# A change to a kernel

A Trainium2 kernel in Tile for eight cores. Each change is traced through the code before it is run; then its result is given, and at the end why.

## The inputs

From the reference program:

~~~python
D_MODEL = 1024
BATCH = 1
SEQ = 256
DEPTH = 2
DEC_BATCH = 1
DEC_SEQ = 256
PAST_LEN = 128
HEAD_DIM = 64
N_HEADS_A = 8
N_KV_A = 2
N_HEADS_B = 8
N_KV_B = 2
WIDTH_A = N_HEADS_A * HEAD_DIM
WIDTH_B = N_HEADS_B * HEAD_DIM
KVW_A = N_KV_A * HEAD_DIM
KVW_B = N_KV_B * HEAD_DIM
MIX_WIDTH = WIDTH_A + WIDTH_B
IN_WIDTH = WIDTH_A + 2 * KVW_A + WIDTH_B + 2 * KVW_B
Q_BLOCK = 128
BAND_BLOCK = 128
WINDOW = 128
ROPE_THETA = 10000.0
GRID_W = 64
D_FF = 2816
CONV_W = 3
D_PLE = 256
NORM_EPS = 1e-5
QK_EPS = 1e-6
ALPHA = (2 * DEPTH) ** 0.25
BETA = (8 * DEPTH) ** -0.25
kernel_name = 'hymba_axial_window_sink_encoder'
F32 = jnp.float32
_drawn_inputs = setup_float32
def setup_float32(seed: int = 0) -> dict:
    key = jax.random.key(0)
    ks = jax.random.split(key, 24)
    nrm = lambda k, shp, s: jax.random.normal(k, shp, F32) * s
    return {
        'x_prompt': nrm(ks[0], (BATCH, SEQ, D_MODEL), 1.0),
        'x_sample': nrm(ks[1], (DEC_BATCH, DEC_SEQ, D_MODEL), 1.0),
        'p_prompt': nrm(ks[2], (DEPTH, BATCH, SEQ, D_PLE), 1.0),
        'p_sample': nrm(ks[3], (DEPTH, DEC_BATCH, DEC_SEQ, D_PLE), 1.0),
        'ln0_g': 1.0 + nrm(ks[4], (D_MODEL,), 0.02),
        'ln0_b': nrm(ks[5], (D_MODEL,), 0.02),
        'w_in': nrm(ks[6], (DEPTH, D_MODEL, IN_WIDTH), D_MODEL ** -0.5),
        'q_norm': 1.0 + nrm(ks[7], (DEPTH, HEAD_DIM), 0.02),
        'k_norm': 1.0 + nrm(ks[8], (DEPTH, HEAD_DIM), 0.02),
        'sink': nrm(ks[9], (DEPTH, N_HEADS_B), 1.0),
        'out_norm_a': 1.0 + nrm(ks[10], (DEPTH, WIDTH_A), 0.02),
        'out_norm_b': 1.0 + nrm(ks[11], (DEPTH, WIDTH_B), 0.02),
        'w_out': nrm(ks[12], (DEPTH, MIX_WIDTH, D_MODEL), BETA * MIX_WIDTH ** -0.5),
        'ln1_g': 1.0 + nrm(ks[13], (DEPTH, D_MODEL), 0.02),
        'ln1_b': nrm(ks[14], (DEPTH, D_MODEL), 0.02),
        'w_up': nrm(ks[15], (DEPTH, D_MODEL, 2 * D_FF), D_MODEL ** -0.5),
        'conv_w': nrm(ks[16], (DEPTH, CONV_W, D_FF), CONV_W ** -0.5),
        'conv_b': nrm(ks[17], (DEPTH, D_FF), 0.01),
        'w_down': nrm(ks[18], (DEPTH, D_FF, D_MODEL), BETA * D_FF ** -0.5),
        'ln2_g': 1.0 + nrm(ks[19], (DEPTH, D_MODEL), 0.02),
        'ln2_b': nrm(ks[20], (DEPTH, D_MODEL), 0.02),
        'w_ple': nrm(ks[21], (DEPTH, D_PLE, D_MODEL), BETA * D_PLE ** -0.5),
        'w_ple_gate': nrm(ks[22], (DEPTH, D_MODEL, D_MODEL), D_MODEL ** -0.5),
        'b_ple_gate': nrm(ks[23], (DEPTH, D_MODEL), 0.01),
    }
def setup_float32(seed=0):
    import zlib
    import numpy as np
    out = dict(_drawn_inputs(seed))
    spreads = {}
    factors = {'q_norm': 8.0,
     'k_norm': 8.0,
     'sink': 8.0,
     'out_norm_a': 6.965,
     'out_norm_b': 7.031,
     'conv_b': 8.0,
     'b_ple_gate': 8.0}
    for name, (base, spread) in spreads.items():
        noise = np.random.default_rng([zlib.crc32(name.encode()), seed]).standard_normal(out[name].shape)
        drawn = base * np.exp(spread * noise) if base else spread * noise
        out[name] = __import__('jax').numpy.asarray(drawn.astype(out[name].dtype))
    for name, factor in factors.items():
        out[name] = (out[name] * factor).astype(out[name].dtype)
    return out
def setup_inputs():
    return {k: jnp.asarray(v).astype(jnp.bfloat16) for k, v in setup_float32(0).items()}
~~~

## The kernel

This version passes the check below. Parts that the changes do not touch are left out, as marked.

~~~python
import math
import numpy as np
import ml_dtypes
from concourse import mybir, bass
F32 = mybir.dt.float32
BF = mybir.dt.bfloat16
H = mybir.dt.float16
AF = mybir.ActivationFunctionType
ALU = mybir.AluOpType
ET = mybir.EngineType
D, S, FF = 1024, 256, 2816
FC = FF // 8
ALPHA = 4.0 ** 0.25
NEG = -1e30
EPS = 1e-5
QKE = 1e-6
ALL8 = ("core_a", "core_b", "hbm")
def input_shard_spec():
    return {
        "w_in": (None, None, "core_a"),
        "conv_w": (None, None, ALL8),
        "conv_b": (None, ALL8),
        "w_down": (None, ALL8, None),
    }
def _tables():
# ... lines 26 to 32 left out
    o512 = np.full((128, 2), 1.0 / 512)
# ... lines 34 to 42 left out
    inv1 = (10000.0 ** (-np.arange(0, 64, 2, dtype=np.float32) / 64)).astype(np.float32)
    a1 = pos[:, None] * inv1[None]
    inv2 = (10000.0 ** (-np.arange(0, 32, 2, dtype=np.float32) / 32)).astype(np.float32)
    a2 = np.concatenate([np.floor(pos / 64)[:, None] * inv2[None], (pos % 64)[:, None] * inv2[None]], -1)
    rope = np.zeros((2, 128, 2, 2, 64), np.float32)
    for t, a in enumerate((a2, a1)):
# ... lines 49 to 54 left out
    for qt in range(2):
        i = qt * 128 + np.arange(128)[:, None]
        j = np.arange(S)[None]
        mask[1, :, qt] = np.where(np.abs(i - j) <= 128, 0.0, NEG)
    cols = np.zeros((2, 128, 16), np.float32)
# ... lines 60 to 64 left out
def kernel(tc, ins, outs):
    nc = tc.nc
    PE, DVE, ACT, POOL, SP = nc.tensor, nc.vector, nc.scalar, nc.gpsimd, nc.sync
    t_fix, t_typ = _tables()
    d_fix = nc.inline_tensor(t_fix, name="c_fix")
    d_typ = nc.inline_tensor(t_typ, name="c_typ")
    def mm(out, l, r, start, stop):
        return PE.matmul(out, lhsT=l, rhs=r, start=start, stop=stop)
    with tc.tile_pool(name="const", bufs=1) as cp, tc.tile_pool(name="w", bufs=1) as wp, \
            tc.tile_pool(name="exch", bufs=1) as ep, tc.tile_pool(name="act", bufs=1) as ap, \
            tc.tile_pool(name="psum", bufs=8, space=bass.MemoryType.PSUM) as pp, \
            tc.manual_schedule(engines={ET.PE, ET.DVE, ET.Activation, ET.Pool, ET.SP}):
        def ps(shape, dt=F32):
            return pp.tile(shape, dt, name="ps", tag="ps")
        def T(shape, dt, name, bufs=1, tag=None):
            return ap.tile(shape, dt, name=name, bufs=bufs, tag=tag or name)
        def F1(shape, name):
            full = ap.tile([128, 512], F32, name=name, tag="f2k", bufs=7)
            return full[0:shape[0]]
        o_all = ep.tile([128, 8, 64], H, name="o_all")
        xt_all = [ep.tile([128, 4, 8, 2, 64], H, name=f"xt_all{i}") for i in range(2)]
        acc = [ep.tile([128, 1024 if i < 3 else 512], H, name=f"acc{i}") for i in range(5)]
# ... lines 87 to 90 left out
        win = [wp.tile([128, 8, 256], BF, name=f"win{l}") for l in range(2)]
        wo_ = wp.tile([128, 8, 1024], BF, name="wo")
        wo = [wo_, wo_]
        whl = wp.tile([128, 8, 512], H, name="whl", tag="wd1")
        whi, wlo = whl[:, :, 0:256], whl[:, :, 256:512]
        wg = wp.tile([128, 8, 1024], BF, name="wg")
        wpl = wp.tile([128, 2, 1024], BF, name="wpl")
        wu = [wp.tile([128, 8, 2 * FC], BF, name="wu0"), None]
        wd = [wp.tile([128, 3, 1024], BF, name="wd0"), None]
        fix = cp.tile([128, 641], F32, name="fix")
        rows0 = cp.tile([16, 128], BF, name="rows0")
# ... lines 102 to 111 left out
        ident, *place = (cb[:, i * 128:(i + 1) * 128] for i in range(3))
        o512 = cb[:, 384:385]
        sel = cb[0:2, 386:514]
        identf, pair, _ = (fix[:, 257 + i * 128:257 + (i + 1) * 128] for i in range(3))
        chain = []
        depth = [5]
        held = [None]
        def after(i, d):
            held[0], depth[0] = i, d
        def load(out, in_):
            i = SP.dma_start(out=out, in_=in_)
            if held[0] is not None:
                tc.add_manual_dep(
# ... lines 125 to 127 left out
                )
                held[0] = None
            if len(chain) >= depth[0]:
                tc.add_manual_dep(
# ... lines 132 to 136 left out
        def kview(name, l):
            return ins[name][l].rearrange("(k p) n -> p k n", p=128)
        def load_in(l, ld):
            w = kview("w_in", l)
            for ks in (slice(0, 4), slice(4, 8)) if l == 0 else (slice(0, 8),):
                ld(win[l][:, ks, 0:128], w[:, ks, bass.ds(sub * 128, 128)])
                for j in range(2):
                    ld(win[l][:, ks, 128 + j * 64:192 + j * 64], w[:, ks, bass.ds((sub // 2) * 64 + 512 + j * 128, 64)])
        UPS = ((0, 176, 0), (0, 176, 1), (176, 176, 0), (176, 176, 1))
        def load_rows(t, name, l, r=None, n=1):
            w = kview(name, l)
            for i in (r or range(0, w.shape[1], n)):
                load(t[:, i:i + n, :], w[:, i:i + n, :])
        def load_up(l, pieces):
            if wu[l] is None:
                wu[1] = wp.tile([128, 8, 2 * FC], BF, name="wu1")
            w = kview("w_up", l)
            for c0, n, gv in pieces:
                    load(wu[l][:, :, gv * FC + c0:gv * FC + c0 + n], w[:, :, bass.ds(pid * FC + gv * FF + c0, n)])
        def load_down(l):
            if l == 1:
                wd[1] = wp.tile([128, 3, 1024], BF, name="wd1", tag="wd1")
            for k in range(3):
                n = 128 if k < 2 else 96
                load(wd[l][0:n, k, :], ins["w_down"][l][k * 128:k * 128 + n, :])
        def load_gate(l):
            load_rows(wg, "w_ple_gate", l)
            load_rows(wpl, "w_ple", l)
        def plain(out, in_):
            SP.dma_start(out=out, in_=in_)
        load_in(0, plain)
        tt = cp.tile([128, 528], F32, name="tt")
# ... lines 169 to 174 left out
        gqk = cp.tile([128, 2, 2, 64], BF, name="gqk")
        for i, nm in enumerate(("q_norm", "k_norm")):
            SP.dma_start(out=gqk[:, :, i, :], in_=ins[nm][:, :].unsqueeze(0).to_broadcast([128, 2, 64]))
        snk = cp.tile([128, 2, 2], BF, name="snk")
        SP.dma_start(out=snk[:], in_=ins["sink"][:, bass.ds(sub * 2, 2)].unsqueeze(0).to_broadcast([128, 2, 2]))
        rows = cp.tile([80, 128], BF, name="rows")
        x_own2 = T([128, 2, 512], BF, "x_own2", 7, tag="f2k")
        vb = cp.tile([128, 10, 512], BF, name="vb")
        bg = cp.tile([2, 2, 512], BF, name="bg")
        crow = cp.tile([8, FC], BF, name="crow")
        p_in2 = T([128, 2, 256], BF, "p_in2", tag="b1a")
        def load_vb(*which):
            for i, nm in which:
                for h in range(2):
                    load(vb[h * 64:(h + 1) * 64, i:i + 2, :], ins[nm][:, h * 512:(h + 1) * 512].unsqueeze(0).to_broadcast([64, 2, 512]))
        def split(t):
            return t
# ... lines 192 to 209 left out
            SP.dma_start(out=split(vb[:, i, :]), in_=ins[nm][:].rearrange("(h f) -> h f", h=2).unsqueeze(1).to_broadcast([2, 64, 512]))
        big.pop(0)()
        big.pop(0)()
        load_vb((2, "ln1_g"), (4, "ln1_b"))
        big.pop(0)()
        load_rows(wpl, "w_ple", 0, None, 2)
        load_up(0, UPS[0:1])
        nhalf = cp.tile([128, 6], F32, name="nhalf")
        DVE.memset(nhalf[:], -0.5)
        mcol = cp.tile([128, 1], BF, name="mcol")
        DVE.memset(mcol[:], 1.0 / 1024)
        identb = cp.tile([128, 128], BF, name="identb")
        DVE.tensor_copy(identb[:], ident)
        gbT = cp.tile([128, 8, 36], BF, name="gbT")
        POOL.memset(gbT[:], 0.0)
        g0 = cp.tile([128, 8], F32, name="g0")
        def ln0_cols():
            t = ps([128, 16], BF)
            PE.transpose(t[:], rows0[:], identb[0:16, 0:16])
            for i in (0, 2, 32, 34):
                DVE.tensor_copy(gbT[:, :, i:i + 2].rearrange("p k g -> p g k"), t[:].rearrange("p (g k) -> p g k", g=2))
            DVE.tensor_copy(g0[:], t[:, 0:8])
        c12h = cp.tile([36, 256], BF, name="c12h")
        gT = cp.tile([128, 80], F32, name="gT")
        tab = cp.tile([128, 2, 2, 2, 3, 64], F32, name="tab")
        gm = cp.tile([128, 2, 2, 2, 64], F32, name="gm")
        snf = cp.tile([128, 2, 2], F32, name="snf")
        ccol = cp.tile([128, 3, 8], F32, name="ccol")
        pT = cp.tile([128, 2, 128], BF, name="pT")
        nsnk = cp.tile([128, 2, 2], F32, name="nsnk")
        epsr = cp.tile([1, 131], F32, name="epsr")
        DVE.memset(epsr[:], 0.0)
        DVE.memset(epsr[:, 0:128], 1.0)
        DVE.memset(epsr[:, 129:130], EPS)
        def tables(l):
            for w in range(2):
                POOL.tensor_scalar(gm[:, l, w, 0, :], in0=gqk[:, l, w, :], scalar1=1.0, scalar2=isA, op0=ALU.subtract, op1=ALU.mult)
                POOL.tensor_scalar(gm[:, l, w, 0, :], in0=gm[:, l, w, 0, :], scalar1=1.0, scalar2=(1.0, 8.0)[w], op0=ALU.add, op1=ALU.mult)
                POOL.tensor_copy(
                    gm[:, l, w, 1, :].rearrange("p (i two) -> p i two", two=2),
                    gm[:, l, w, 0, :].rearrange("p (i two) -> p i two", two=2)[:, :, ::-1])
                nh = 2 - w
                for c in range(2):
                    o = tab[:, l, c, :, 2 * w:2 * w + nh, :]
                    i0 = rope[:, c, :, :].unsqueeze(2).to_broadcast([128, 2, nh, 64])
                    i1 = gm[:, l, w, c, :].unsqueeze(1).unsqueeze(1).to_broadcast([128, 2, nh, 64])
                    POOL.tensor_tensor(o, in0=i0, in1=i1, op=ALU.mult)
        def make_gT():
            t = ps([128, 80], BF)
            PE.transpose(t[:], rows[:], identb[0:80, 0:80])
            ACT.activation(gT[:], t[:], AF.Copy)
        p_in = T([128, 256], BF, "p_in")
        def consts_a():
            p_b = T([128, 256], BF, "p_b")
            POOL.tensor_scalar(p_b[:], in0=p_in2[:, 1, :], scalar1=isB, scalar2=None, op0=ALU.mult)
            POOL.tensor_scalar(p_in[:], in0=p_in2[:, 0, :], scalar1=isA, scalar2=None, op0=ALU.mult)
            POOL.tensor_tensor(p_in[:], in0=p_in[:], in1=p_b[:], op=ALU.add)
        def consts_b():
            tc_, tp_ = ps([128, 3, 8], BF), ps([128, 2, 128], BF)
            for ft in range(3):
                w = 128 if ft < 2 else 96
                PE.transpose(tc_[:w, ft, :], crow[:, ft * 128:ft * 128 + w], identb[0:8, 0:8])
            for k in range(2):
                PE.transpose(tp_[:, k, :], p_in[:, k * 128:(k + 1) * 128], identb[:])
            return tc_, tp_
        def consts_c(tc_, tp_):
            ACT.activation(pT[:], tp_[:], AF.Copy)
            ACT.activation(ccol[:, 0:2, :], tc_[:, 0:2, :], AF.Copy)
            ACT.activation(ccol[:96, 2, :], tc_[:96, 2, :], AF.Copy)
        def warm(n):
            t = ps([128, 512])
            for _ in range(n):
                mm(t[:], ident, cb[:, 0:512], True, True)
        outs_all = [x[:] for x in (o_all, xt_all[0], xt_all[1], *acc)]
        with tc.collective(replica_groups=[list(range(8))], shared_outs=outs_all, sems=32) as cc:
            def sem(l, i):
                return cc.sems[l * 16 + i]
            CORD = (0, 1, 3, 2)
            HALF = (slice(0, 256), slice(256, 512))
            def stat_tile():
                t = ps([128, 3])
                mm(t[:], epsr[:, 0:128], epsr[:, 128:131], True, False)
                return t
            def half(dst, st, i, **kw):
                c = HALF[i]
                in0, in1 = kw.pop("in0"), kw.pop("in1")
                DVE.scalar_tensor_tensor(dst[:, c], in0=in0[i][:] if isinstance(in0, list) else in0[:, c], in1=in1[:, c], accum_out=st[:, i, 0:1], op1=ALU.add, **kw)
                junk = T([128, 256], H, "junk", 2)
                ACT.activation(junk[:], dst[:, c], AF.Square, accum_out=st[:, i, 1:2])
            def chain_a(st, t):
                DVE.tensor_scalar(st[:, :, 2], in0=st[:, :, 0], scalar1=-1.0, scalar2=None, op0=ALU.mult)
                for i in range(2):
                    mm(t[:], pair, st[:, i], False, i == 1)
            def chain_b(t):
                va = T([128, 5], F32, "va")
                DVE.tensor_scalar(va[:, 3:4], in0=t[:, 0:1], scalar1=t[:, 2:3], scalar2=t[:, 1:2], op0=ALU.mult, op1=ALU.add)
                DVE.tensor_scalar(va[:, 3:4], in0=va[:, 3:4], scalar1=EPS, scalar2=None, op0=ALU.max)
                POOL.tensor_tensor(va[:, 4:5], in0=va[:, 3:4], in1=nhalf[:, 0:1], op=ALU.pow)
                DVE.tensor_copy(va[:, 2:3], t[:, 2:3])
                return va
            def final_norm(h, st, t, xf, sends):
                chain_a(st, t)
                warm(2)
                hg = T([128, 512], F32, "xa")
                DVE.tensor_tensor(hg[:], in0=h[:], in1=vb[:, 7, :], op=ALU.mult)
                va = chain_b(t)
                cs = [slice(i * 256, i * 256 + 256) for i in range(2)]
                for i, c in enumerate(cs):
                    DVE.scalar_tensor_tensor(hg[:, c], in0=vb[:, 7, c], scalar=va[:, 2:3], in1=hg[:, c], op0=ALU.mult, op1=ALU.add)
                    DVE.scalar_tensor_tensor(xf[:, c], in0=hg[:, c], scalar=va[:, 4:5], in1=vb[:, 9, c], op0=ALU.mult, op1=ALU.add)
                    sends(i, c)
            def chain_c(h, va, xn):
                for i in range(2):
                    c = slice(i * 256, i * 256 + 256)
                    DVE.tensor_scalar(xn[:, c], in0=h[:, c], scalar1=va[:, 2:3], scalar2=va[:, 4:5], op0=ALU.add, op1=ALU.mult)
            def normalise(h, st, t, xn, w=4):
                chain_a(st, t)
                warm(w)
                chain_c(h, chain_b(t), xn)
            def gather(xn, gi, l, slot, sm):
                tp = {c: ps([128, 128], H) for c in CORD}
                xs = T([128, 4, 2, 64], H, "xs")
                dst = xt_all[slot]
                for c in CORD:
                    PE.transpose(tp[c][:], xn[:, c * 128:(c + 1) * 128], ident)
                for c in CORD:
                    for h in range(2):
                        kb = h * 4 + c
                        gc, bc = (gT[:, i * 16 + l * 8 + kb:i * 16 + l * 8 + kb + 1] for i in (gi, gi + 1))
                        if c == 1:
                            ACT.activation(xs[:, c, h, :], tp[c][:, h * 64:(h + 1) * 64], AF.Identity, scale=gc, bias=bc)
                        else:
                            DVE.tensor_scalar(xs[:, c, h, :], in0=tp[c][:, h * 64:(h + 1) * 64], scalar1=gc, scalar2=bc, op0=ALU.mult, op1=ALU.add)
                for k in range(2):
                    cc.remote_dma_broadcast_einops(dst[:, 0, :, k, :], xs[:, 0, k, :], remote_sem=sm[k], repeat="R p f -> S p R f")
# ... lines 345 to 349 left out
            def resid(xn, vi):
                xa = T([128, 512], F32, "xa")
                DVE.scalar_tensor_tensor(xa[:], in0=xn[:], scalar=ALPHA, in1=vb[:, vi, :], op0=ALU.mult, op1=ALU.mult)
                if vi:
                    resid_b(xa, vi + 2)
                return xa
            def resid_b(xa, vi):
                DVE.scalar_tensor_tensor(xa[:], in0=vb[:, vi, :], scalar=ALPHA, in1=xa[:], op0=ALU.mult, op1=ALU.add)
            def arrived(slot, sm):
                for k in range(2):
                    cc.wait_inc(sm[k], 16, acquire=[xt_all[slot][:, 0, :, k, :]])
                for i, c in enumerate(CORD[1:]):
                    cc.wait_inc(sm[2 + i], 16, acquire=[xt_all[slot][:, c]])
            xT = wp.tile([128, 8, 2, S], BF, name="xT", tag="wu1")
# ... lines 364 to 369 left out
            sh = T([128, 4, 36], BF, "sh")
            POOL.memset(sh[:], 0.0)
            ed = T([128, 2, 2, 3], F32, "ed")
            def intake(a):
                t = ps([128, 8, 128], BF)
                for k in range(8):
                    PE.transpose(t[:, k, :], x_tok[:, a, k * 128:(k + 1) * 128], identb[:])
                o = xT[:, :, a // 2, (a % 2) * 128:(a % 2) * 128 + 128]
                if a % 2 == 0:
                    ACT.activation(o, t[:], AF.Copy)
                else:
                    DVE.tensor_copy(o, t[:])
            def bnst(a):
                for j in range(2):
                    DVE.bn_stats(bn[:, a, j, :], x_tok[:, a, j * 512:(j + 1) * 512])
                DVE.bn_aggr(mv[:, a, :], bn[:, a].rearrange("p j n -> p (j n)"))
            def stats(s):
                m = mv[:, 2 * s:2 * s + 2, :]
                DVE.tensor_scalar(sd2[:, s], in0=m[:, :, 1], scalar1=EPS, scalar2=None, op0=ALU.add)
                POOL.tensor_tensor(rstd[:, s], in0=sd2[:, s], in1=nhalf[:, 0:2], op=ALU.pow)
                DVE.tensor_scalar(st3[:, 2 * s:2 * s + 2, 0], in0=m[:, :, 0], scalar1=-1.0, scalar2=None, op0=ALU.mult)
                DVE.tensor_tensor(ed[:, s], in0=e3, in1=sd2[:, s].unsqueeze(2).to_broadcast([128, 2, 3]), op=ALU.mult)
            def stats_b(s):
                DVE.tensor_tensor(st3[:, 2 * s:2 * s + 2, 1], in0=sd2[:, s], in1=rstd[:, s], op=ALU.mult)
            def stats_sh():
                DVE.tensor_copy(sh[:, :, 0:2], st3[:])
                DVE.tensor_tensor(sh[:, :, 2:4], in0=st3[:], in1=sh[:, :, 0:2], op=ALU.subtract)
                DVE.tensor_copy(sh[:, :, 32:36], sh[:, :, 0:4])
            def stats_row():
                t = ps([36, 4, 128], BF)
                for a in range(4):
                    PE.transpose(t[:, a, :], sh[:, a, :], identb[:])
                ACT.activation(row4[:], t[:], AF.Copy)
            pz = {}
            def own_rows():
                h0b = F1([128, 512], "h0b")
                DVE.tensor_scalar(h0b[:], in0=x_own2[:, 1, :], scalar1=isB, scalar2=None, op0=ALU.mult)
                for i in range(2):
                    c = slice(i * 256, i * 256 + 256)
                    DVE.scalar_tensor_tensor(h0[:, c], in0=x_own2[:, 0, c], scalar=isA, in1=h0b[:, c], op0=ALU.mult, op1=ALU.add, accum_out=st[:, i, 0:1])
            def own_squares():
                for i in range(2):
                    junk = T([128, 256], H, "junk", 2)
                    ACT.activation(junk[:], h0[:, i * 256:i * 256 + 256], AF.Square, accum_out=st[:, i, 1:2])
            def proj0():
                for s in range(2):
                    pz[s] = ps([128, 2, 256])
                t = ps([36, 256])
                for kb in range(8):
                    for s in range(2):
                        for a in range(2):
                            mm(pz[s][:, a, :], xT[:, kb, s, a * 128:(a + 1) * 128], whi[:, kb, :], kb == 0 and a == 0, False)
                for kb in range(8):
                    mm(t[:], gbT[:, kb, :], win[0][:, kb, :], kb == 0, kb == 7)
                ACT.activation(c12h[:], t[:], AF.Copy)
                DVE.tensor_tensor(c12h[32:36, :], in0=t[32:36, :], in1=c12h[32:36, :], op=ALU.subtract)
                stats_row()
                own_rows()
                for s in range(2):
                    for kb in range(8):
                        for a in range(2):
                            mm(pz[s][:, a, 0:192], xT[:, kb, s, a * 128:(a + 1) * 128], wlo[:, kb, 0:192], False, False)
                    for a in range(2):
                        mm(pz[s][:, a, :], row4[:, 2 * s + a, :], c12h[:], False, a == 1)
            def proj1():
                for s in range(2):
                    pz[s] = ps([128, 2, 256])
                for c in CORD:
                    for h, s, a in ([(h, s, a) for h in range(2) for s in range(2) for a in range(2)] if c == 0 else
                                    [(h, s, a) for s in range(2) for a in range(2) for h in range(2)]):
                                for r in range(2):
                                    i = mm(pz[s][r * 64:(r + 1) * 64, a, :], xt_all[1][:, c, 4 * s + 2 * a + r, h, :], win[1][:, h * 4 + c, :],
                                           c == CORD[0] and h == 0 and a == 0, c == CORD[3] and h == 1 and a == 1)
                return i
# ... lines 444 to 459 left out
            stats(0)
            def fold(kb):
                ACT.activation(whi[:, kb, :], win[0][:, kb, :], AF.Copy, scale=g0[:, kb:kb + 1])
            def fold_lo(kb):
                DVE.scalar_tensor_tensor(wlo[:, kb, :], in0=win[0][:, kb, :], scalar=g0[:, kb:kb + 1], in1=whi[:, kb, :], op0=ALU.mult, op1=ALU.subtract)
            for kb in range(4):
# ... lines 466 to 488 left out
            for l in range(2):
# ... lines 490 to 493 left out
                def rope_a(s):
                    z = pz[s]
                    sqs[s] = T([128, 2, 192], F32, "sq", 2)
                    ss = sss[s] = T([128, 2, 3], F32, "ss", 2)
                    if s == 0 and l == 0:
                        ACT.activation(sqs[s][:], z[:, :, 0:192], AF.Square)
                    else:
                        for a in range(2):
                            for h in range(3):
                                c = slice(h * 64, h * 64 + 64)
                                ACT.activation(sqs[s][:, a, c], z[:, a, c], AF.Square, accum_out=ss[:, a, h:h + 1])
                def rope_a2(s):
                    ss = sss[s]
                    if s == 0 and l == 0:
                        DVE.tensor_reduce(out=ss[:], in_=sqs[s][:].rearrange("p a (h d) -> p a h d", h=3), axis=mybir.AxisListType.X, op=ALU.add)
                    DVE.scalar_tensor_tensor(ss[:], in0=ss[:], scalar=isA, in1=ed[:, s] if l == 0 else e3, op0=ALU.mult, op1=ALU.add)
                    rs = rss[s] = T([128, 2, 3], F32, "rs", 2)
                    POOL.tensor_tensor(rs[:].rearrange("p a h -> p (a h)"), in0=ss[:].rearrange("p a h -> p (a h)"), in1=nhalf[:, 0:6], op=ALU.pow)
                def rope_t1(s):
                    z = pz[s]
                    t1 = t1s[s] = T([128, 2, 192], F32, "t1", 2)
                    DVE.tensor_tensor(t1[:], in0=z[:, :, 0:192], in1=tab[:, l, 0].rearrange("p a h d -> p a (h d)"), op=ALU.mult)
                def v_out(s):
                    for a in range(2):
                        ACT.activation(v_sb[:, s, a, :], pz[s][:, a, 192:256], AF.Copy, scale=rstd[:, s, a:a + 1] if l == 0 else 1.0)
                def rope_t2(s):
                    z = pz[s]
                    t2 = t2s[s] = T([128, 2, 192], F32, "t2", 2)
                    DVE.tensor_tensor(
                        t2[:].rearrange(pairs, two=2), in0=z[:, :, 0:192].rearrange(pairs, two=2)[:, :, :, ::-1],
                        in1=tab[:, l, 1].rearrange("p a h (i two) -> p a (h i) two", two=2), op=ALU.mult)
                def rope_add(s):
                    t1 = t1s[s]
                    DVE.tensor_tensor(t1[:], in0=t1[:], in1=t2s[s][:], op=ALU.add)
                def rope_c(s):
                    t1, rs = t1s[s], rss[s]
                    qkr = qks[s] = T([128, 2, 3, 64], H, "qkr", 2)
                    DVE.tensor_tensor(
                        qkr[:], in0=t1[:].rearrange("p a (h d) -> p a h d", h=3),
                        in1=rs[:].unsqueeze(3).to_broadcast([128, 2, 3, 64]), op=ALU.mult)
                tqk = {}
                def rope_d1(s):
                    qkr = qks[s]
                    tqk[s] = ps([64, 3, 2, 128], H)
                    for a in range(2):
                        for h in range(3):
                            PE.transpose(tqk[s][:, h, a, :], qkr[:, a, h, :], ident)
                def rope_d2(s):
                    o = qkT[:, :, s, :].rearrange("p h (a t) -> p h a t", a=2)
                    ACT.activation(o, tqk[s][:], AF.Copy)
                o_send = T([128, 8, 64], H, "o_send")
                scp, Ps, dens, ess, mx, nms, PTs, tpts = {}, {}, {}, {}, {}, {}, {}, {}
                def masks(s):
                    for j in range(2):
                        scp[s, j] = ps([128, 2, S])
                        mm(scp[s, j][:], identb[:], mask, True, False)
                def scores(s):
                    for j in range(2):
                        for a in range(2):
                            mm(scp[s, j][:, a, :], qkT[:, j, s, a * 128:(a + 1) * 128], qkT[:, 2, s, :], False, a == 1)
                def rowmax(s, j):
                    mx[s, j] = T([128, 2], F32, "mx", 4)
                    DVE.tensor_reduce(out=mx[s, j][:], in_=scp[s, j][:], axis=mybir.AxisListType.X, op=ALU.max)
                def negmax(s, j):
                    if j == 0:
                        nms[s] = T([128, 2, 2], F32, "nmx", 2)
                    DVE.tensor_scalar(nms[s][:, j, :], in0=mx[s, j][:], scalar1=-1.0, scalar2=nsnk[:, l, j:j + 1], op0=ALU.mult, op1=ALU.min)
                def expo(s, j):
                    P = Ps[s, j] = T([128, 2, S], H, "P", 4)
                    if j == 0:
                        dens[s] = T([128, 2, 2], F32, "den", 2)
                    else:
                        es = ess[s] = T([128, 2, 2], F32, "es", 2)
                        DVE.tensor_tensor(es[:], in0=nms[s][:], in1=snf[:, l, :].unsqueeze(2).to_broadcast([128, 2, 2]), op=ALU.add)
                        if s == 1:
                            ACT.activation(es[:], es[:], AF.Exp)
# ... lines 570 to 573 left out
                def den_add(s, j=slice(0, 2)):
                    DVE.tensor_tensor(dens[s][:, j], in0=dens[s][:, j], in1=ess[s][:, j], op=ALU.add)
                def den_rec(s, j=slice(0, 2)):
                    DVE.reciprocal(dens[s][:, j], dens[s][:, j])
                rTs, rbs = {}, {}
                def rden_t(s):
                    t = ps([2, 2, 128])
                    for a in range(2):
                        PE.transpose(t[:, a, :], dens[s][:, :, a], identf)
                    rTs[s] = T([2, 2, 128], H, "rT", 2)
                    DVE.tensor_copy(rTs[s][:], t[:])
                def rden_b(s):
                    t = ps([128, 256])
                    mm(t[:], sel, rTs[s][:].rearrange("p a t -> p (a t)"), True, True)
                    rbs[s] = T([128, 256], F32, "rb", 2)
                    ACT.activation(rbs[s][:], t[:], AF.Copy)
                def ptr(s, j):
                    P = Ps[s, j]
                    t = ps([128, 2, 2, 128], H)
                    for k in range(2):
                        for a in range(2):
                            PE.transpose(t[:, k, a, :], P[:, a, k * 128:(k + 1) * 128], ident)
                    tpts[s, j] = t
                def pt_out(s, j):
                    t = tpts[s, j]
                    PTs[s, j] = T([128, 2, 2, 128], H, "PT", 4)
                    if (s, j) == (1, 0):
                        ACT.activation(PTs[s, j][:], t[:], AF.Copy)
                    else:
                        DVE.tensor_copy(PTs[s, j][:], t[:])
                pos = {}
                def pv(s, j):
                    if j == 0:
                        pos[s] = ps([128, 256])
                    po = pos[s]
                    for k in range(2):
                        mm(po[j * 64:(j + 1) * 64, :], v_sb[:, s, k, :], PTs[s, j][:, k, :, :].rearrange("p a t -> p (a t)"), k == 0, k == 1)
                def o_out(s):
                    DVE.tensor_tensor(o_send[:, s * 4:s * 4 + 4, :].rearrange("p r t -> p (r t)"), in0=pos[s][:], in1=rbs[s][:], op=ALU.mult)
# ... lines 613 to 665 left out
                if l == 0:
                    tst = stat_tile()
                    chain_a(st, tst)
                warm(2)
                rowmax(1, 0)
# ... lines 671 to 680 left out
                pt_out(0, 0)
                rden_t(0)
                pt_out(0, 1)
                warm(1)
                v_out(1)
                ptr(1, 0)
                pt_out(1, 0)
                den_add(1)
                den_rec(1)
                ptr(1, 1)
                pt_out(1, 1)
                rden_t(1)
                rden_b(0)
                pv(0, 0)
                if l == 0:
                    va = chain_b(tst)
                pv(0, 1)
                rden_b(1)
                pv(1, 0)
                o_out(0)
                pv(1, 1)
                o_out(1)
                if l == 0:
                    chain_c(h0, va, xn0)
                    xa = resid(xn0, 0)
                cc.remote_dma_broadcast_einops(o_all[:], o_send[:], remote_sem=sem(l, 0), rearrange="R p S f -> S p R f")
                warm(5)
                if l == 0:
                    cst = consts_b()
                    warm(1)
                cc.wait_inc(sem(l, 0), 16, acquire=[o_all[:]])
                def ple():
                    pl = ps([128, 512])
                    for k in range(2):
                        for h in range(2):
                            mm(pl[h * 64:(h + 1) * 64, :], pT[:, k, l * 64:(l + 1) * 64], wpl[:, k, h * 512:(h + 1) * 512], k == 0, k == 1)
                    return pl
                sqo = T([128, 8, 64], H, "sqo")
                og = T([128, 8, 64], H, "og")
                ACT.activation(sqo[:], o_all[:], AF.Square)
                if l == 0:
                    consts_c(*cst)
                gsl = gT[:, 64:80].rearrange("p (a b k) -> p a b k", a=2, b=2)[:, :, l, :]
                for ab in range(2):
                    iog = DVE.tensor_tensor(og[:, ab * 4:ab * 4 + 4, :], in0=o_all[:, ab * 4:ab * 4 + 4, :],
                                      in1=gsl[:, ab, :].unsqueeze(2).to_broadcast([128, 4, 64]), op=ALU.mult)
                if l == 0:
                    resid_b(xa, 1)
                after(iog, 5)
                if l == 0:
                    load_up(0, UPS[1:])
                else:
                    load_up(1, UPS[3:])
                    load_down(1)
                pm = [ps([128, 512]) for _ in range(2)]
                pr = ps([128, 2])
                for ab in range(2):
                    for k in range(4):
                        kb = ab * 4 + k
                        for h in range(2):
                            mm(pm[ab][h * 64:(h + 1) * 64, :], og[:, kb, :], wo[l][:, kb, h * 512:(h + 1) * 512], k == 0, k == 3)
                        if kb == 0:
                            for i in range(8):
                                for h in range(2):
                                    mm(pr[h * 64:(h + 1) * 64, i // 4:i // 4 + 1], sqo[:, i, :], o512, i % 4 == 0, i % 4 == 3)
                rr = T([128, 2], F32, "rr")
                DVE.tensor_scalar(rr[:], in0=pr[:], scalar1=EPS, scalar2=None, op0=ALU.add)
                POOL.tensor_tensor(rr[:], in0=rr[:], in1=nhalf[:, 0:2], op=ALU.pow)
                h1 = T([128, 512], F32, "h1")
                st = T([128, 2, 3], F32, "st")
                tst = stat_tile()
                pl = ple()
                pg = [ps([128, 256]) for _ in HALF]
                for j, c in enumerate(HALF):
                    for h in range(2):
                        mm(pg[j][h * 64:(h + 1) * 64, :], sel[:, h * 64:(h + 1) * 64], bg[:, l, c], True, False)
                warm(2)
                DVE.scalar_tensor_tensor(xa[:], in0=pm[0][:], scalar=rr[:, 0:1], in1=xa[:], op0=ALU.mult, op1=ALU.add)
                for i in range(2):
                    half(h1, st, i, in0=pm[1], scalar=rr[:, 1:2], in1=xa, op0=ALU.mult)
                xn = T([128, 512], H, "xn")
                normalise(h1, st, tst, xn)
                sm = [sem(l, i) for i in (1, 14, 2, 3, 4)]
                xs = gather(xn, 0, l, 0, sm)
                pls = T([128, 512], H, "pls")
                ACT.activation(pls[:], pl[:], AF.Copy, scale=0.5)
                xa = resid(xn, 2 + l)
                arrived(0, sm)
                def gate(cs):
                    for j in range(2):
                        for c in cs:
                            for k in range(2):
                                for h in range(2):
                                    o = h * 512 + j * 256
                                    mm(pg[j][h * 64:(h + 1) * 64, :], xs[:, c, k, :], wg[:, k * 4 + c, o:o + 256], False, c == CORD[3] and k == 1)
                gate(CORD[:2])
                DVE.tensor_tensor(xa[:], in0=pls[:], in1=xa[:], op=ALU.add)
                def gated():
                    gate(CORD[2:])
                    gz = F1([128, 512], "gz").bitcast(H)
                    th, pw = gz[:, 0:512], gz[:, 512:1024]
                    for j, c in enumerate(HALF):
                        ACT.activation(th[:, c], pg[j][:], AF.Tanh, scale=0.5)
                        DVE.tensor_tensor(pw[:, c], in0=th[:, c], in1=pls[:, c], op=ALU.mult)
                    return pw
                u = T([128, 3, 512], H, "u")
                pts, aa, ww = {}, {}, {}
                ups = []
                def up(ft, gv, cs=CORD, hs=(0, 1)):
                    n = 128 if ft < 2 else 96
                    if cs[0] == CORD[0] and hs[0] == 0:
                        pts[ft, gv] = ps([128, 2, S])
                    pt = pts[ft, gv][:n].rearrange("p s (r t) -> p (s r) t", r=4)
                    for c in cs:
                        for h in hs:
                            w = wu[l][:, h * 4 + c, gv * FC + ft * 128:gv * FC + ft * 128 + n]
                            ups.append(mm(pt, w, xt_all[0][:, c, :, h, :], c == CORD[0] and h == 0, c == CORD[3] and h == 1))
                def cA(ft):
                    n = 128 if ft < 2 else 96
                    a = aa[ft] = F1([n, 512], "a")
                    ACT.activation(a.rearrange("p (s t) -> p s t", s=2), pts[ft, 0][:n], AF.Identity, scale=ccol[0:n, ft, l * 3 + 1:l * 3 + 2], bias=ccol[0:n, ft, 6 + l:7 + l])
                def cC(ft):
                    n = 128 if ft < 2 else 96
                    g = pts[ft, 0][:n]
                    a3 = aa[ft].rearrange("p (s t) -> p s t", s=2)
                    DVE.scalar_tensor_tensor(a3[:, :, 1:S], in0=g[:, :, 0:S - 1], scalar=ccol[0:n, ft, l * 3:l * 3 + 1], in1=a3[:, :, 1:S], op0=ALU.mult, op1=ALU.add)
                    DVE.scalar_tensor_tensor(a3[:, :, 0:S - 1], in0=g[:, :, 1:S], scalar=ccol[0:n, ft, l * 3 + 2:l * 3 + 3], in1=a3[:, :, 0:S - 1], op0=ALU.mult, op1=ALU.add)
                def cS(ft):
                    n = 128 if ft < 2 else 96
                    w_ = ww[ft] = F1([n, 512], "w_")
                    ACT.activation(w_, aa[ft], AF.Square, scale=math.sqrt(0.044715))
                def cM(ft):
                    DVE.scalar_tensor_tensor(ww[ft], in0=ww[ft], scalar=1.0, in1=aa[ft], op0=ALU.add, op1=ALU.mult)
                def cT(ft):
                    ACT.activation(ww[ft], ww[ft], AF.Tanh, scale=math.sqrt(2.0 / math.pi))
                def cH(ft):
                    DVE.tensor_scalar(ww[ft], in0=ww[ft], scalar1=1.0, scalar2=0.5, op0=ALU.add, op1=ALU.mult)
                    POOL.tensor_tensor(aa[ft], in0=aa[ft], in1=ww[ft], op=ALU.mult)
                def cU(ft):
                    n = 128 if ft < 2 else 96
                    DVE.tensor_tensor(u[:n, ft, :], in0=aa[ft], in1=pts[ft, 1][:n].rearrange("p s t -> p (s t)"), op=ALU.mult)
                for h in range(2):
                    up(0, 0, CORD[:1], (h,))
                    up(1, 0, CORD[:1], (h,))
                up(0, 0, CORD[1:])
                up(1, 0, CORD[1:])
                for ft, gv in ((2, 0), (0, 1), (1, 1), (2, 1)):
                    up(ft, gv)
                    if (ft, gv) == (2, 0) and l == 0:
                        after(ups[0], 4)
                        load_down(0)
                        load_vb((6, "ln2_g"), (8, "ln2_b"))
                        load_in(1, load)
                        load_rows(wo_, "w_out", 1, None, 2)
                for f, ft in ((cA, 0), (cA, 1), (cC, 0), (cS, 0), (cC, 1), (cA, 2), (cS, 1), (cM, 0), (cT, 0), (cC, 2), (cM, 1),
                              (cS, 2), (cT, 1), (cH, 0), (cM, 2), (cH, 1), (cT, 2), (cU, 0), (cH, 2), (cU, 1), (cU, 2)):
                    f(ft)
                part = T([128, 4, 1024], H, "part", tag="b8b")
                for i0 in (0, 2):
                    pd = {}
                    order = [(ft, i, hf) for ft in range(3) for i in (i0, i0 + 1) for hf in range(2)]
                    if i0 == 2:
                        order.sort(key=lambda o: (o[1], o[0], o[2]) if o[1] < 3 else (o[1], o[2], o[0]))
                    for ft, i, hf in order:
                        n = 128 if ft < 2 else 96
                        if ft == 0:
                            pd[i, hf] = ps([128, 512])
                        mm(pd[i, hf][:], u[:n, ft, i::4], wd[l][:n, ft, hf * 512:(hf + 1) * 512], ft == 0, ft == 2)
                    for i in (i0, i0 + 1):
                        if i < 3:
                            ACT.activation(part[:, i, 0:512], pd[i, 0][:], AF.Copy)
                            DVE.tensor_copy(part[:, i, 512:1024], pd[i, 1][:])
                            cc.remote_dma_broadcast_einops(
                                acc[i][:].rearrange_multi_partition("(r t) f -> r t f", r=8),
                                part[:, i, :],
                                remote_sem=sem(l, 5 + i), rearrange="R (S t) f -> S R t f", sizes={"S": 8})
                        else:
                            DVE.tensor_copy(part[:, i, 0:512], pd[i, 0][:])
                            ACT.activation(part[:, i, 512:1024], pd[i, 1][:], AF.Copy)
                            for q in range(2):
                                c = slice(q * 512, q * 512 + 512)
                                cc.remote_dma_broadcast_einops(
                                    acc[3 + q][:].rearrange_multi_partition("(r t) f -> r t f", r=8),
                                    part[:, i, c],
                                    remote_sem=sem(l, 8 + 5 * q), rearrange="R (S t) f -> S R t f", sizes={"S": 8})
                if l == 0:
                    tables(1)
                pw = gated()
                t = [ps([128, 256]) for _ in HALF]
                for i in range(3):
                    cc.wait_inc(sem(l, 5 + i), 16, acquire=[acc[i][:]])
                    for j in range(2):
                        for q in range(2):
                            mm(t[j][q * 64:(q + 1) * 64, :], place[i // 2][:, (i % 2) * 64:(i % 2) * 64 + 64], acc[i][:, q * 512 + j * 256:q * 512 + j * 256 + 256], i == 0, False)
                for j, c in enumerate(HALF):
                    for q in range(2):
                        mm(t[j][q * 64:(q + 1) * 64, :], ident[:, q * 64:q * 64 + 64], pw[:, c], False, False)
                for q in range(2):
                    cc.wait_inc(sem(l, 8 + 5 * q), 16, acquire=[acc[3 + q][:]])
                for j, c in enumerate(HALF):
                    for q in range(2):
                        iplace = mm(t[j][q * 64:(q + 1) * 64, :], place[1][:, 64:128], acc[3 + q][:, c], False, True)
                h2 = T([128, 512], F32, "h1")
                st = T([128, 2, 3], F32, "st")
                tst = stat_tile()
                warm(3)
                if l == 0:
                    after(iplace, 4)
                    load_rows(wg, "w_ple_gate", 1, range(3))
                for i in range(2):
                    half(h2, st, i, in0=t, scalar=1.0, in1=xa, op0=ALU.mult)
                sm = [sem(l, i) for i in (9, 15, 10, 11, 12)]
                if l == 0:
                    xn = T([128, 512], H, "xn")
                    normalise(h2, st, tst, xn)
                    gather(xn, 2, 0, 1, sm)
                    warm(4)
                    xa = resid(xn, 6)
                    arrived(1, sm)
                else:
                    xf = T([128, 512], BF, "xf")
                    final_norm(h2, st, tst, xf, lambda pc, c: cc.remote_dma_broadcast_einops(
                        fin[pc], xf[:, c], remote_sem=sm[pc], repeat="R p f -> S p R f"))
                    for pc in range(2):
                        cc.wait_inc(sm[pc], 16, acquire=[fin[pc]])
                        for h in range(2):
                            for s in range(2):
                                (SP, ACT, POOL)[(pc * 4 + h * 2 + s) % 3].dma_start(
                                    out=outs[s][0, :, h * 512 + pc * 256:h * 512 + pc * 256 + 256].rearrange("(r j) f -> j r f", r=4),
                                    in_=fin[pc][h * 64:(h + 1) * 64, s * 4:s * 4 + 4, :],
                                )
~~~

## The check

Each version is built for the chip and then run in the instruction-level simulator with its race detector on. The run must end, and the outputs must be finite and agree with the reference within bounds. A version can fail by a data race, a semaphore race, a deadlock, NaN or inf, wrong values, a read of memory that it has not written, or a refusal by the build. The simulator fills memory that was never written with NaN and refuses most reads of bytes that still belong to an earlier tile. Tile gives a tile its slot at its first write; tiles of one tag take their slots in the order in which the code first writes them, while other ready work may be reordered; a deadlock over slots is found when the kernel is built.

## Change 1, to the kernel above

~~~diff
--- before.py
+++ after.py
@@ -237,10 +237,11 @@
         ccol = cp.tile([128, 3, 8], F32, name="ccol")
         pT = cp.tile([128, 2, 128], BF, name="pT")
         nsnk = cp.tile([128, 2, 2], F32, name="nsnk")
-        epsr = cp.tile([1, 131], F32, name="epsr")
+        epsr = cp.tile([1, 133], F32, name="epsr")
         DVE.memset(epsr[:], 0.0)
         DVE.memset(epsr[:, 0:128], 1.0)
         DVE.memset(epsr[:, 129:130], EPS)
+        DVE.memset(epsr[:, 131:133], EPS)
         def tables(l):
             for w in range(2):
                 POOL.tensor_scalar(gm[:, l, w, 0, :], in0=gqk[:, l, w, :], scalar1=1.0, scalar2=isA, op0=ALU.subtract, op1=ALU.mult)
@@ -708,6 +709,8 @@
                 if l == 0:
                     cst = consts_b()
                     warm(1)
+                pr = ps([128, 2])
+                mm(pr[:], epsr[:, 0:128], epsr[:, 131:133], True, False)
                 cc.wait_inc(sem(l, 0), 16, acquire=[o_all[:]])
                 def ple():
                     pl = ps([128, 512])
@@ -732,20 +735,22 @@
                 else:
                     load_up(1, UPS[3:])
                     load_down(1)
-                pm = [ps([128, 512]) for _ in range(2)]
-                pr = ps([128, 2])
-                for ab in range(2):
+                pm0 = ps([128, 512])
+                pm1 = [ps([128, 256]) for _ in HALF]
+                for k in range(4):
+                    for h in range(2):
+                        mm(pm0[h * 64:(h + 1) * 64, :], og[:, k, :], wo[l][:, k, h * 512:(h + 1) * 512], k == 0, k == 3)
+                    if k == 0:
+                        for i in range(8):
+                            for h in range(2):
+                                mm(pr[h * 64:(h + 1) * 64, i // 4:i // 4 + 1], sqo[:, i, :], o512, False, i == 7)
+                for j in range(2):
                     for k in range(4):
-                        kb = ab * 4 + k
                         for h in range(2):
-                            mm(pm[ab][h * 64:(h + 1) * 64, :], og[:, kb, :], wo[l][:, kb, h * 512:(h + 1) * 512], k == 0, k == 3)
-                        if kb == 0:
-                            for i in range(8):
-                                for h in range(2):
-                                    mm(pr[h * 64:(h + 1) * 64, i // 4:i // 4 + 1], sqo[:, i, :], o512, i % 4 == 0, i % 4 == 3)
+                            o = h * 512 + j * 256
+                            mm(pm1[j][h * 64:(h + 1) * 64, :], og[:, 4 + k, :], wo[l][:, 4 + k, o:o + 256], k == 0, k == 3)
                 rr = T([128, 2], F32, "rr")
-                DVE.tensor_scalar(rr[:], in0=pr[:], scalar1=EPS, scalar2=None, op0=ALU.add)
-                POOL.tensor_tensor(rr[:], in0=rr[:], in1=nhalf[:, 0:2], op=ALU.pow)
+                POOL.tensor_tensor(rr[:], in0=pr[:], in1=nhalf[:, 0:2], op=ALU.pow)
                 h1 = T([128, 512], F32, "h1")
                 st = T([128, 2, 3], F32, "st")
                 tst = stat_tile()
@@ -755,9 +760,9 @@
                     for h in range(2):
                         mm(pg[j][h * 64:(h + 1) * 64, :], sel[:, h * 64:(h + 1) * 64], bg[:, l, c], True, False)
                 warm(2)
-                DVE.scalar_tensor_tensor(xa[:], in0=pm[0][:], scalar=rr[:, 0:1], in1=xa[:], op0=ALU.mult, op1=ALU.add)
+                DVE.scalar_tensor_tensor(xa[:], in0=pm0[:], scalar=rr[:, 0:1], in1=xa[:], op0=ALU.mult, op1=ALU.add)
                 for i in range(2):
-                    half(h1, st, i, in0=pm[1], scalar=rr[:, 1:2], in1=xa, op0=ALU.mult)
+                    half(h1, st, i, in0=pm1, scalar=rr[:, 1:2], in1=xa, op0=ALU.mult)
                 xn = T([128, 512], H, "xn")
                 normalise(h1, st, tst, xn)
                 sm = [sem(l, i) for i in (1, 14, 2, 3, 4)]
@@ -832,6 +837,8 @@
                         load_vb((6, "ln2_g"), (8, "ln2_b"))
                         load_in(1, load)
                         load_rows(wo_, "w_out", 1, None, 2)
+                if l == 0:
+                    tables(1)
                 for f, ft in ((cA, 0), (cA, 1), (cC, 0), (cS, 0), (cC, 1), (cA, 2), (cS, 1), (cM, 0), (cT, 0), (cC, 2), (cM, 1),
                               (cS, 2), (cT, 1), (cH, 0), (cM, 2), (cH, 1), (cT, 2), (cU, 0), (cH, 2), (cU, 1), (cU, 2)):
                     f(ft)
@@ -863,8 +870,6 @@
                                     acc[3 + q][:].rearrange_multi_partition("(r t) f -> r t f", r=8),
                                     part[:, i, c],
                                     remote_sem=sem(l, 8 + 5 * q), rearrange="R (S t) f -> S R t f", sizes={"S": 8})
-                if l == 0:
-                    tables(1)
                 pw = gated()
                 t = [ps([128, 256]) for _ in HALF]
                 for i in range(3):
~~~

### Trace

1. The diff, hunk by hunk.
- Hunk 1: `epsr` widens from `[1, 131]` to `[1, 133]` float32, with a new memset of columns 131 and 132 to `EPS`.
- Hunk 2: `pr = ps([128, 2])` moves ahead of `cc.wait_inc(sem(l, 0), 16, ...)`. One matmul seeds it from `epsr` with start True, stop False.
- Hunk 3: `pm` (two full-width tiles) becomes `pm0` of `[128, 512]` and `pm1`, two tiles of `[128, 256]`. The `sqo` matmuls all take start False and stop `i == 7`. The DVE add of `EPS` goes away, and the POOL power takes `in0=pr[:]`. These tiles carry the PSUM tag `ps`, with 8 bufs.
- Hunk 4: `pm0` feeds the DVE op on `xa`; `half` gets the list `pm1`.
- Hunks 5 and 6: `tables(1)` moves from after the down projection to before the conv/GELU sequence. It touches `gm` and `tab[:, 1]`.

2. Hunk 1. The first memset zeros all 133 columns, then columns 0 to 127 become 1.0, column 129 `EPS`, and columns 131 and 132 `EPS`. `stat_tile` still reads `epsr[:, 128:131]`, that is 0, `EPS`, 0, so its values are unchanged. All memsets precede any read, and every column has a writer. Growth is 8 bytes per partition.

3. Hunk 2, the seed. `mm(pr[:], epsr[:, 0:128], epsr[:, 131:133], True, False)` has K = 1, M = 128, N = 2, and gives 1.0 * `EPS` in both columns on all 128 partitions. Its operands are both float32 in SBUF, and its output is float32 in one bank. `stat_tile` has the same form with N = 3.

4. Is the accumulation onto the seed sound? On PSUM the Trainium skill states that a first-flag matmul clears the bits of its whole bank on the quadrants it writes, then overwrites and sets the bits of its own columns. The seed covers all four quadrants and both columns. The later `mm(pr[h * 64:(h + 1) * 64, i // 4:i // 4 + 1], sqo[:, i, :], o512, False, i == 7)` therefore adds. First trip, i = 0, h = 0: partitions 0 to 63, column 0, `EPS` plus the first term. Middle trip, i = 4: column 1, `EPS` plus its first term. Last, i = 7, h = 1: partitions 64 to 127, column 1. Each column collects four terms plus `EPS`.

5. Column 0 ends at i = 3 without a stop flag, because stop is only at i = 7. The skill says the last flag behaves as no flag on the hardware, so the value stands. No other tile can share the bank while `pr` lives, since each `ps` tile takes one bank.

6. Does the sum equal the former one? Before, `rr` was (mean of squares + `EPS`) to the power -0.5, with the addition on DVE. Now `pr` already holds mean plus `EPS`, and the exponent `nhalf[:, 0:2]` is -0.5. The arithmetic agrees up to rounding.

7. Who reads `pr`, and on which engine? The new line is `POOL.tensor_tensor(rr[:], in0=pr[:], in1=nhalf[:, 0:2], op=ALU.pow)`. `POOL` is `nc.gpsimd`, by `PE, DVE, ACT, POOL, SP = nc.tensor, nc.vector, nc.scalar, nc.gpsimd, nc.sync`. `pr` comes from `ps`, which allocates from `pp`, opened with `space=bass.MemoryType.PSUM`. So a GpSimd instruction takes a PSUM operand directly.

8. Could that be legal? The skill's PSUM page gives GpSimd neither a read nor a write path to PSUM, and says that any GpSimd operation with a PSUM operand fails the compiler back end's verifier. The engine is named explicitly, not through `nc.any`, so Tile has no choice of engine to make. In the version before, `DVE.tensor_scalar(rr[:], in0=pr[:], ...)` did the PSUM read and left an SBUF tile for POOL; the deletion removed exactly that bridge.

9. The other printed POOL powers serve as comparison for the operand's memory. `chain_b` uses `va[:, 3:4]`, `stats` uses `sd2[:, s]`, and `rope_a2` uses `ss[:]`. The `va` and `ss` tiles come from `T`, the SBUF pool, after DVE has read PSUM; the creation of `sd2` is left out. The new line is not of that kind. This instruction is refused when the kernel is built.

10. Hunk 3, slot count. The order of first writes is `pr`, `pm0`, `pm1[0]`, `pm1[1]`, `tst`, `pl`, `pg[0]`, `pg[1]`: eight tiles, equal to `bufs=8`. The `warm(2)` that follows wants a ninth. Does it lock up? `pr` is last read by the `rr` operation, which depends only on matmuls already issued on PE ahead of `warm(2)`. Were that reader allowed, its end would free the slot without needing anything from `warm`. No cycle of waits arises there.

11. After that, `normalise` calls `warm(4)` following `chain_a`. By then `pm0` is read by the `xa` line and `pm1` by `half`, all on DVE, with inputs issued earlier. At l = 0, `tc_` and `tp_` are also live when `pr` is seeded; `consts_c(*cst)` on ACT drains them and needs only `o_all` ahead of it through the square, not `pr`. These close.

12. Hunk 3, matmuls into `pm1`. For j = 0, h = 0, o = 0, columns 0 to 255 of `wo`; for j = 1, h = 1, o = 768, columns 768 to 1023, the last 256 of 1024. Output partitions are `h * 64` to `h * 64 + 63`, start at k = 0 per half, on distinct quadrants, so the two halves do not clear each other. `og[:, 4 + k, :]` runs over 4 to 7, the former ab = 1 range. `pm0` covers k = 0 to 3, the former ab = 0 range.

13. Hunk 4. `half` has `in0=in0[i][:] if isinstance(in0, list) else in0[:, c]`, so a list of two `[128, 256]` tiles matches `dst[:, c]`. `rr[:, 1:2]` is a `[P, 1]` SBUF scalar. Only one tensor input is PSUM, as DVE requires.

14. Hunks 5 and 6. `tables(1)` reads `gqk` and `rope`, both loaded at the start, and writes `gm[:, 1]` and `tab[:, 1]`. The printed readers of `tab[:, l]` in layer 1 come later. Its POOL operations now precede `cH`'s product on POOL; that costs time but waits on nothing from the GELU sequence.

15. Weighing. The seed, the split of `pm1`, the slots and the moved `tables(1)` all hold. The certain fault is step 7: a GpSimd read of a PSUM tile, which precludes a built kernel on every schedule and is met before any simulation. The forecast is a refusal by the build at the `rr` power.

Verdict before the run: the build refuses it (chance of passing: 3 in 100).

### Result

The version was refused by the build.

~~~text
ValueError: I-722 (InstTensorTensor): ins[0], tensor 'ps_663', is in PSUM, which the Pool engine (nc.gpsimd) cannot read or write, and the compiler refuses it. Issue this instruction on nc.vector or nc.scalar, or give it a tensor in SBUF
~~~

## Trying a fix

Step 7 found it, and step 8 foresaw the refusal: I-722's `ins[0]`, tensor `ps_663`, is `pr` in the POOL power that writes `rr`. The repair must put the finished sum into SBUF before POOL reads it, here through DVE; no other printed POOL line takes a `ps` tile.

~~~diff
--- before.py
+++ after.py
@@ -751,5 +751,6 @@
                             mm(pm1[j][h * 64:(h + 1) * 64, :], og[:, 4 + k, :], wo[l][:, 4 + k, o:o + 256], k == 0, k == 3)
                 rr = T([128, 2], F32, "rr")
-                POOL.tensor_tensor(rr[:], in0=pr[:], in1=nhalf[:, 0:2], op=ALU.pow)
+                DVE.tensor_copy(rr[:], pr[:])
+                POOL.tensor_tensor(rr[:], in0=rr[:], in1=nhalf[:, 0:2], op=ALU.pow)
                 h1 = T([128, 512], F32, "h1")
                 st = T([128, 2, 3], F32, "st")
~~~

DVE may read PSUM, and POOL then sees only SBUF tiles, so the refusal goes. `EPS` stays in the seed and is added once. Eight `ps` tiles are live before `warm(2)`; its slot comes free when the copy ends, and that needs only matmuls issued earlier on PE. The early seed has not been simulated yet, which leaves some risk, but it and the moved `tables(1)` trace clean, so a pass is likely. Chance of passing: 88 in 100.

The patched version passed the check.

The pass confirms that moving the sum to SBUF cures the refusal, and that the seed, the split of `pm1` and the early `tables(1)` run together; no run tested one of them alone, and the patched version was not run on a chip. A DVE instruction stands again between `pr` and the power, so the change's direct hand-over is given up. Adding `EPS` in that DVE instruction would serve as well if the seed were dropped and the `sqo` matmuls took back their start flag `i % 4 == 0` and their stop flag `i % 4 == 3`.

## Why change 1 failed

The rule stands in the message and in the Trainium skill's page on PSUM, which agree: the Pool engine can neither read nor write PSUM. In the kernel before the change, DVE read `pr` and left its sum in `rr`, an SBUF tile from `T`; the Pool power read only `rr` and `nhalf`, both in SBUF.

No program exists, because the build refuses this version.

The trace in hindsight. The forecast was right, by the real cause, and steps 7 and 8 decided it. Step 9 is false where it says that DVE has read PSUM for `ss`: in `rope_a` it is ACT that reads `z`, filling `ss` through `accum_out`, or filling `sqs`, which DVE then reduces from SBUF. The comparison stands, since `ss` is in SBUF either way. The result settles the legality of the Pool operand. The patched version keeps the seed, the slot order, the split of `pm1` and the moved `tables(1)`, so its run bears out the conclusions of steps 3 to 6 and 10 to 14 taken together.

To carry over. When a change adds a GpSimd instruction or alters one's operands, check which pool each operand, the output included, comes from: none may be in PSUM. Deleting a Vector or Scalar instruction that stood between a PSUM tile and a GpSimd instruction is one way to break this.
